# Pairing the SSD decay-broadcast matmuls across two PSUM banks and reordering the chunk jobs around them

A Trainium2 kernel in raw Bass, reviewed for correctness before it was run.

## The reference

~~~python
import math
import jax
import jax.numpy as jnp
from jax import lax
import numpy as np
D_MODEL = 1024
BATCH = 1
SEQ = 256
DEPTH = 1
DEC_BATCH = 8
DEC_SEQ = 1
PAST_LEN = 256
PAGE_SIZE = 128
N_HEADS = 16
N_KV_HEADS = 8
HEAD_DIM = 64
ATT_WIDTH = N_HEADS * HEAD_DIM
KV_WIDTH = N_KV_HEADS * HEAD_DIM
Q_BLOCK = 128
FORGET_BIAS_INIT = 3.0
SSM_EXPAND = 2
D_INNER = SSM_EXPAND * D_MODEL
SSM_HEAD_DIM = 64
SSM_HEADS = D_INNER // SSM_HEAD_DIM
SSM_GROUPS = 4
D_STATE = 128
CONV_WIDTH = 4
CONV_DIM = D_INNER + 2 * SSM_GROUPS * D_STATE
SSD_CHUNK = 128
N_EXPERTS = 16
N_EXPERT_GROUPS = 4
EXPERTS_PER_GROUP = N_EXPERTS // N_EXPERT_GROUPS
TOP_K = 2
D_FF_EXPERT = D_MODEL // 2
IN_SIZES = (ATT_WIDTH, KV_WIDTH, KV_WIDTH, N_HEADS, D_INNER, CONV_DIM, SSM_HEADS, D_MODEL, D_MODEL)
IN_DIM = ATT_WIDTH + 2 * KV_WIDTH + N_HEADS + D_INNER + CONV_DIM + SSM_HEADS + 2 * D_MODEL
EPS = 1e-6
kernel_name = 'fox_ssd_gated_moe_adaln_decode_step'
def _block(n, size):
    return size if n % size == 0 else n
def split_cols(p, sizes):
    out, o = [], 0
    for s in sizes:
        out.append(p[..., o:o + s])
        o += s
    return out
def rms_norm(x, g):
    xf = x.astype(jnp.float32)
    y = xf * lax.rsqrt(jnp.mean(xf * xf, axis=-1, keepdims=True) + EPS)
    return y.astype(x.dtype) * g
def forgetting_attention(q, cf_q, qpos, k, v, cf_k):
    b, lq = q.shape[0], q.shape[1]
    lk = k.shape[1]
    r = N_HEADS // N_KV_HEADS
    blk = _block(lq, Q_BLOCK)
    nb = lq // blk
    qb = q.reshape(b, nb, blk, N_KV_HEADS, r, HEAD_DIM).transpose(1, 0, 2, 3, 4, 5)
    cqb = cf_q.reshape(b, nb, blk, N_KV_HEADS, r).transpose(1, 0, 3, 4, 2)
    pb = qpos.reshape(nb, blk)
    ck = cf_k.reshape(b, lk, N_KV_HEADS, r).transpose(0, 2, 3, 1)
    kpos = jnp.arange(lk)
    scale = HEAD_DIM ** -0.5
    def one_block(args):
        qi, ci, pi = args
        s = jnp.einsum('bqgrd,bkgd->bgrqk', qi, k).astype(jnp.float32) * scale
        s = s + ci[..., :, None] - ck[..., None, :]
        s = jnp.where(kpos[None, :] <= pi[:, None], s, -jnp.inf)
        p = jax.nn.softmax(s, axis=-1).astype(v.dtype)
        return jnp.einsum('bgrqk,bkgd->bqgrd', p, v)
    o = lax.map(one_block, (qb, cqb, pb))
    return o.transpose(1, 0, 2, 3, 4, 5).reshape(b, lq, ATT_WIDTH)
def ssd_scan(xs, dt, a, bm, cm, s0, chunk):
    b, l, g, r, p = xs.shape
    nc = l // chunk
    ch = lambda t: t.reshape((b, nc, chunk) + t.shape[2:])
    xd = ch(xs * dt[..., None])
    acs = jnp.cumsum(ch(dt * a), axis=2)
    bm, cm = ch(bm), ch(cm)
    tri = jnp.tril(jnp.ones((chunk, chunk), dtype=bool))[:, :, None, None]
    seg = acs[:, :, :, None] - acs[:, :, None, :]
    lmat = jnp.exp(jnp.where(tri, seg, -jnp.inf))
    cb = jnp.einsum('bctgn,bcsgn->bctsg', cm, bm)
    y_diag = jnp.einsum('bctsg,bctsgr,bcsgrp->bctgrp', cb, lmat, xd)
    decay_end = jnp.exp(acs[:, :, -1:] - acs)
    st = jnp.einsum('bcsgn,bcsgr,bcsgrp->cbgrpn', bm, decay_end, xd)
    cdec = jnp.exp(acs[:, :, -1]).transpose(1, 0, 2, 3)
    def step(s, inp):
        st_c, d_c = inp
        return s * d_c[..., None, None] + st_c, s
    s_fin, s_prev = lax.scan(step, s0, (st, cdec))
    y_off = jnp.einsum('bctgn,bctgr,cbgrpn->bctgrp', cm, jnp.exp(acs), s_prev)
    return (y_diag + y_off).reshape(b, l, g, r, p), s_fin
def mamba2_branch(z, xbc, dtr, ssm0, conv0, w):
    b, l = xbc.shape[0], xbc.shape[1]
    r = SSM_HEADS // SSM_GROUPS
    f32 = jnp.float32
    xa = jnp.concatenate([conv0.astype(xbc.dtype), xbc], axis=1)
    conv = w['conv_b'] + sum(xa[:, i:i + l] * w['conv_w'][i] for i in range(CONV_WIDTH))
    conv_new = xa[:, xa.shape[1] - (CONV_WIDTH - 1):]
    u = jax.nn.silu(conv)
    xs, bm, cm = split_cols(u, (D_INNER, SSM_GROUPS * D_STATE, SSM_GROUPS * D_STATE))
    xs = xs.reshape(b, l, SSM_GROUPS, r, SSM_HEAD_DIM).astype(f32)
    bm = bm.reshape(b, l, SSM_GROUPS, D_STATE).astype(f32)
    cm = cm.reshape(b, l, SSM_GROUPS, D_STATE).astype(f32)
    dt = jax.nn.softplus(dtr.astype(f32) + w['dt_bias'].astype(f32)).reshape(b, l, SSM_GROUPS, r)
    a = -jnp.exp(w['a_log'].astype(f32)).reshape(SSM_GROUPS, r)
    s0 = ssm0.astype(f32).reshape(b, SSM_GROUPS, r, SSM_HEAD_DIM, D_STATE)
    y, s_fin = ssd_scan(xs, dt, a, bm, cm, s0, _block(l, SSD_CHUNK))
    y = y + w['d_skip'].astype(f32).reshape(SSM_GROUPS, r)[..., None] * xs
    y = y.reshape(b, l, D_INNER) * jax.nn.silu(z.astype(f32))
    yg = y.reshape(b, l, SSM_GROUPS, D_INNER // SSM_GROUPS)
    yg = yg * lax.rsqrt(jnp.mean(yg * yg, axis=-1, keepdims=True) + EPS)
    y = yg.reshape(b, l, D_INNER).astype(z.dtype) * w['g_ssm']
    s_new = s_fin.reshape(b, SSM_HEADS, SSM_HEAD_DIM, D_STATE).astype(z.dtype)
    return y, s_new, conv_new
def grouped_moe(h, w_router, b_router, w_gate, w_up, w_down):
    shp = h.shape
    t = h.reshape(-1, shp[-1])
    f32 = jnp.float32
    logits = (t @ w_router).astype(f32) + b_router.astype(f32)
    probs = jax.nn.softmax(logits, axis=-1)
    pg = probs.reshape(-1, N_EXPERT_GROUPS, EXPERTS_PER_GROUP)
    gsel = jnp.argmax(jnp.max(pg, axis=-1), axis=-1)
    pin = jnp.take_along_axis(pg, gsel[:, None, None], axis=1)[:, 0]
    vals, idx = lax.top_k(pin, TOP_K)
    wts = vals / jnp.sum(vals, axis=-1, keepdims=True)
    eid = gsel[:, None] * EXPERTS_PER_GROUP + idx
    comb = jnp.sum(jax.nn.one_hot(eid, N_EXPERTS, dtype=f32) * wts[..., None], axis=1)
    act = jax.nn.silu(jnp.einsum('td,edf->tef', t, w_gate)) * jnp.einsum('td,edf->tef', t, w_up)
    act = act * comb.astype(act.dtype)[..., None]
    y = jnp.einsum('tef,efd->td', act, w_down)
    return y.reshape(shp)
def layer(x, c, past, ssm0, conv0, w, w_router, b_router):
    b, l = x.shape[0], x.shape[1]
    mod = jax.nn.silu(c) @ w['w_mod'] + w['b_mod']
    sh1, sc1, gt1, sh2, sc2, gt2 = [m[:, None, :] for m in jnp.split(mod, 6, axis=-1)]
    h = rms_norm(x, w['g_norm1']) * (1 + sc1) + sh1
    proj = h @ w['w_in']
    q, k, v, fl, z, xbc, dtr, ga, gb = split_cols(proj, IN_SIZES)
    q = rms_norm(q.reshape(b, l, N_HEADS, HEAD_DIM), w['g_q'])
    k = rms_norm(k.reshape(b, l, N_KV_HEADS, HEAD_DIM), w['g_k'])
    v = v.reshape(b, l, N_KV_HEADS, HEAD_DIM)
    logf = jax.nn.log_sigmoid(fl.astype(jnp.float32) + w['b_f'].astype(jnp.float32))
    if past is None:
        k_all, v_all, lf_all = k, v, logf
    else:
        k_all = jnp.concatenate([past[0].astype(k.dtype), k], axis=1)
        v_all = jnp.concatenate([past[1].astype(v.dtype), v], axis=1)
        lf_all = jnp.concatenate([past[2].astype(jnp.float32), logf], axis=1)
    cf = jnp.cumsum(lf_all, axis=1)
    qpos = (k_all.shape[1] - l) + jnp.arange(l)
    o_att = forgetting_attention(q, cf[:, cf.shape[1] - l:], qpos, k_all, v_all, cf)
    y_ssm, ssm_new, conv_new = mamba2_branch(z, xbc, dtr, ssm0, conv0, w)
    m = jax.nn.sigmoid(ga) * (o_att @ w['w_pa']) + jax.nn.sigmoid(gb) * (y_ssm @ w['w_pb'])
    x = x + gt1 * (m @ w['w_o'])
    h2 = rms_norm(x, w['g_norm2']) * (1 + sc2) + sh2
    x = x + gt2 * grouped_moe(h2, w_router, b_router, w['w_gate'], w['w_up'], w['w_down'])
    return x, (k, v, logf.astype(x.dtype), ssm_new, conv_new)
def setup_inputs(seed: int = 0) -> dict:
    key = jax.random.key(seed)
    ks = iter(jax.random.split(key, 48))
    f32 = jnp.float32
    n_pages = PAST_LEN // PAGE_SIZE
    n_pool = (DEC_BATCH * n_pages * 5 + 3) // 4
    def nrm(shape, scale):
        return jax.random.normal(next(ks), shape, f32) * scale
    x_prompt = nrm((BATCH, SEQ, D_MODEL), 1.0)
    x_sample = nrm((DEC_BATCH, DEC_SEQ, D_MODEL), 1.0)
    cache_k = nrm((DEPTH, n_pool, PAGE_SIZE, N_KV_HEADS, HEAD_DIM), 1.0)
    cache_v = nrm((DEPTH, n_pool, PAGE_SIZE, N_KV_HEADS, HEAD_DIM), 1.0)
    cache_logf = jax.nn.log_sigmoid(FORGET_BIAS_INIT + nrm((DEPTH, n_pool, PAGE_SIZE, N_HEADS), 1.0))
    state_ssm = nrm((DEPTH, DEC_BATCH, SSM_HEADS, SSM_HEAD_DIM, D_STATE), 0.1)
    state_conv = nrm((DEPTH, DEC_BATCH, CONV_WIDTH - 1, CONV_DIM), 1.0)
    perm = jax.random.permutation(next(ks), n_pool)
    page_table = perm[:DEC_BATCH * n_pages].reshape(DEC_BATCH, n_pages).astype(jnp.int32)
    c_prompt = nrm((BATCH, D_MODEL), 1.0)
    c_sample = nrm((DEC_BATCH, D_MODEL), 1.0)
    w_mod = nrm((DEPTH, D_MODEL, 6 * D_MODEL), 0.5 * D_MODEL ** -0.5)
    b_mod = nrm((DEPTH, 6 * D_MODEL), 0.02)
    g_norm1 = 1.0 + nrm((DEPTH, D_MODEL), 0.05)
    g_norm2 = 1.0 + nrm((DEPTH, D_MODEL), 0.05)
    w_in = nrm((DEPTH, D_MODEL, IN_DIM), D_MODEL ** -0.5)
    b_f = FORGET_BIAS_INIT + nrm((DEPTH, N_HEADS), 0.5)
    g_q = 1.0 + nrm((DEPTH, HEAD_DIM), 0.05)
    g_k = 1.0 + nrm((DEPTH, HEAD_DIM), 0.05)
    conv_w = nrm((DEPTH, CONV_WIDTH, CONV_DIM), CONV_WIDTH ** -0.5)
    conv_b = nrm((DEPTH, CONV_DIM), 0.02)
    dt0 = jnp.exp(jax.random.uniform(next(ks), (DEPTH, SSM_HEADS), f32, math.log(1e-3), math.log(1e-1)))
    dt_bias = dt0 + jnp.log(-jnp.expm1(-dt0))
    a_log = jnp.log(jax.random.uniform(next(ks), (DEPTH, SSM_HEADS), f32, 1.0, 16.0))
    d_skip = 1.0 + nrm((DEPTH, SSM_HEADS), 0.1)
    g_ssm = 1.0 + nrm((DEPTH, D_INNER), 0.05)
    w_pa = nrm((DEPTH, ATT_WIDTH, D_MODEL), ATT_WIDTH ** -0.5)
    w_pb = nrm((DEPTH, D_INNER, D_MODEL), D_INNER ** -0.5)
    w_o = nrm((DEPTH, D_MODEL, D_MODEL), D_MODEL ** -0.5)
    w_router = nrm((D_MODEL, N_EXPERTS), D_MODEL ** -0.5)
    b_router = nrm((N_EXPERTS,), 0.01)
    w_gate = nrm((DEPTH, N_EXPERTS, D_MODEL, D_FF_EXPERT), D_MODEL ** -0.5)
    w_up = nrm((DEPTH, N_EXPERTS, D_MODEL, D_FF_EXPERT), D_MODEL ** -0.5)
    w_down = nrm((DEPTH, N_EXPERTS, D_FF_EXPERT, D_MODEL), D_FF_EXPERT ** -0.5)
    return {'x_prompt': x_prompt, 'x_sample': x_sample, 'cache_k': cache_k, 'cache_v': cache_v,
            'cache_logf': cache_logf, 'state_ssm': state_ssm, 'state_conv': state_conv,
            'page_table': page_table, 'c_prompt': c_prompt, 'c_sample': c_sample,
            'w_mod': w_mod, 'b_mod': b_mod, 'g_norm1': g_norm1, 'g_norm2': g_norm2, 'w_in': w_in,
            'b_f': b_f, 'g_q': g_q, 'g_k': g_k, 'conv_w': conv_w, 'conv_b': conv_b,
            'dt_bias': dt_bias, 'a_log': a_log, 'd_skip': d_skip, 'g_ssm': g_ssm,
            'w_pa': w_pa, 'w_pb': w_pb, 'w_o': w_o, 'w_router': w_router, 'b_router': b_router,
            'w_gate': w_gate, 'w_up': w_up, 'w_down': w_down}
def reference(x_prompt, x_sample, cache_k, cache_v, cache_logf, state_ssm, state_conv, page_table,
              c_prompt, c_sample, w_mod, b_mod, g_norm1, g_norm2, w_in, b_f, g_q, g_k, conv_w, conv_b,
              dt_bias, a_log, d_skip, g_ssm, w_pa, w_pb, w_o, w_router, b_router, w_gate, w_up, w_down):
    bp = x_prompt.shape[0]
    db = x_sample.shape[0]
    yp, ys = x_prompt, x_sample
    kp, vp, lp, sp, cp = [], [], [], [], []
    kq, vq, lq, sq, cq = [], [], [], [], []
    for l in range(DEPTH):
        w = dict(w_mod=w_mod[l], b_mod=b_mod[l], g_norm1=g_norm1[l], g_norm2=g_norm2[l], w_in=w_in[l],
                 b_f=b_f[l], g_q=g_q[l], g_k=g_k[l], conv_w=conv_w[l], conv_b=conv_b[l],
                 dt_bias=dt_bias[l], a_log=a_log[l], d_skip=d_skip[l], g_ssm=g_ssm[l],
                 w_pa=w_pa[l], w_pb=w_pb[l], w_o=w_o[l], w_gate=w_gate[l], w_up=w_up[l], w_down=w_down[l])
        ssm_zero = jnp.zeros((bp, SSM_HEADS, SSM_HEAD_DIM, D_STATE), x_prompt.dtype)
        conv_zero = jnp.zeros((bp, CONV_WIDTH - 1, CONV_DIM), x_prompt.dtype)
        yp, st = layer(yp, c_prompt, None, ssm_zero, conv_zero, w, w_router, b_router)
        kp.append(st[0]); vp.append(st[1]); lp.append(st[2]); sp.append(st[3]); cp.append(st[4])
        past = (cache_k[l][page_table].reshape(db, -1, N_KV_HEADS, HEAD_DIM),
                cache_v[l][page_table].reshape(db, -1, N_KV_HEADS, HEAD_DIM),
                cache_logf[l][page_table].reshape(db, -1, N_HEADS))
        ys, st = layer(ys, c_sample, past, state_ssm[l], state_conv[l], w, w_router, b_router)
        kq.append(st[0]); vq.append(st[1]); lq.append(st[2]); sq.append(st[3]); cq.append(st[4])
    return (yp, ys,
            jnp.stack(kp), jnp.stack(vp), jnp.stack(lp), jnp.stack(sp), jnp.stack(cp),
            jnp.stack(kq), jnp.stack(vq), jnp.stack(lq), jnp.stack(sq), jnp.stack(cq))
_drawn_inputs = setup_inputs
def setup_inputs(seed=0):
    import zlib
    import numpy as np
    out = dict(_drawn_inputs(seed))
    spreads = {}
    factors = {'g_q': 6.185, 'b_router': 4.135}
    for name, (base, spread) in spreads.items():
        noise = np.random.default_rng([zlib.crc32(name.encode()), seed]).standard_normal(out[name].shape)
        drawn = base * np.exp(spread * noise) if base else spread * noise
        out[name] = jnp.asarray(drawn.astype(out[name].dtype))
    for name, factor in factors.items():
        out[name] = (out[name] * factor).astype(out[name].dtype)
    return out
~~~

## The kernel before

This version failed with a data race:

~~~text
PsumBankConflict: PSUM bank conflict (core 0): PE WRITE(bank4) and the earlier PE WRITE(bank4) both use PSUM bank 4, partitions 0-31, and nothing orders them: the earlier instruction is PE instruction #1101 and engine PE is only synchronized with PE instructions through #1076. PSUM collision: two Tensor Engine matmuls from different row tiles (stationary operands at SBUF partitions 0 and 64, tiling mode 32x128) write the same PSUM bank quadrant (partitions 0-127 and 0-127) without ordering. The PE array runs different row tiles of one tiling mode concurrently; on trn2 this is NRT error 1004 (PSUM_COLLISION) at 4 or more fp32 columns per matmul and silently wrong sums at 1-2 columns. Order the two with a semaphore wait, or put them on different banks. (neuron-cc's scheduler fences such pairs, in a pass concourse does not run; Tile serializes the accesses to each PSUM bank.)
Prior Instruction I-6797 :  PE Matmult wait:S[bank_read4]>=22 out=[dt.float32@bank4_set:[[512, 128], [1, 128]]] in=[dt.float32@cums_set:[[256, 32], [1, 128]], dt.float32@identity_set:[[128, 32], [0, 128]]] start_tensor_calc=True stop_tensor_calc=True tile_size=(32, 128) tile_position=(0, 0) 
Current Instruction I-6798 :  PE Matmult out=[dt.float32@bank4_set+128:[[512, 128], [1, 128]]] in=[dt.float32@cums_set+16384:[[256, 32], [1, 128]], dt.float32@identity_set+8257:[[128, 32], [0, 128]]] start_tensor_calc=True stop_tensor_calc=True tile_size=(32, 128) tile_position=(64, 0) 
~~~

Parts that the change does not touch are left out, as marked.

~~~python
import concourse.bass as bass
from concourse import mybir
from contextlib import ExitStack
F32 = mybir.dt.float32
BF16 = mybir.dt.bfloat16
I32 = mybir.dt.int32
ALU = mybir.AluOpType
ACT = mybir.ActivationFunctionType
AX = mybir.AxisListType
D = 1024
NP, NS = 256, 8
T = NP + NS
NC = NS + 1
KD = D // 128
NH, NKV, HD = 16, 8, 64
PAGE, NPG = 128, 2
KVW = NKV * HD
DI, SH, SG, NST = 2048, 32, 4, 128
CD = DI + 2 * SG * NST
NCB = CD // 128
NXB = DI // 128
HB = SH + NH
NE, EPG, NG, FF = 16, 4, 4, 512
EPS = 1e-6
COL_K, COL_V, COL_F = D, D + KVW, D + 2 * KVW
COL_Z = COL_F + NH
COL_X = COL_Z + DI
COL_DT = COL_X + CD
COL_G = COL_DT + SH
IN_DIM = COL_G + 2 * D
TOK = [(0, 128), (128, 128), (256, NS)]
SW = 256
SLOT = KD * SW
NSLOT = 6
NBANK = 7
BLK = 64
XW = 3 + NP + 4 * NS
XO = XW - 3
def build(nc, t):
    ctx = ExitStack()
    with ctx:
        def sb(name, shape, dt=F32):
            return ctx.enter_context(nc.sbuf_tensor(name, shape, dt))
        def sem(name):
            return ctx.enter_context(nc.semaphore(name))
# ... lines 46 to 49 left out
        gsc = sb("norm_gain", [128, KD, NC])
        ident = sb("identity", [128, 128])
        nident = sb("neg_identity", [64 + HB, HB])
        ntri = sb("neg_triangle", [128, 3 * 128 + 1])
# ... lines 54 to 82 left out
        fd = sb("dt_logf", [HB, T])
        acsT = sb("cums", [64 + HB, NP])
        ex = sb("expand_in", [SH, 2 * NS + 1])
        tokc = sb("token_cols", [128, 7 * 32])
# ... lines 87 to 95 left out
        ARENA = 14848
# ... lines 97 to 159 left out
        def rows3(o, n=NE):
            return mr[:, o:o + 3 * n].rearrange("p (a e) -> p a e", a=3)
        lg, o1, o2, eq, lm, rk1, cmb = (rows3(48 * i) for i in range(7))
        og = rows3(336, 4)
        tokw = rows3(348, 1 + NE)
        shw = mr[:, 400:432].rearrange("p (w e) -> p w e", w=2)
        rw = [mr[:, 432 + 4 * i:435 + 4 * i] for i in range(8)]
        cnt = mr[:, 464:464 + NE]
        thc = mr[:, 480:484]
        idf = mr[:, 484:492]
        wsl = mr[:, 492:500]
        rstd = mr[:, 500:503]
        past = mr[:, 503:504]
        idx = sb("token_rows", [128, NE // 2], I32)
        asb = sb("assigned_bf", [128, 3, NE], BF16)
        rounds_sb = sb("rounds", [1, 1], I32)
        ysb = zsS[:].rearrange("p c b -> p (c b)")[:, 0:KD * NS].rearrange("p (c b) -> p c b", c=KD)
        ygs = zsS[:].rearrange("p c b -> p (c b)")[:, KD * NS:2 * KD * NS].rearrange("p (c b) -> p c b", c=KD)
        yout = yq[:, 0:3 * D].rearrange("p (a d) -> p a d", a=3)
        banks = [ctx.enter_context(nc.psum_tensor(f"bank{i}", [128, 512], F32)) for i in range(8)]
        sbank = banks[7]
        jobs = [("cT",), ("vecs",)] + [("xt", a, f) for a in range(3) for f in range(2)]
        jobs += [("ssq", 0), ("mod", 1), ("modt", 1), ("cst", 0), ("cst", 1), ("mod", 0), ("modt", 0), ("fd",)]
        jobs += [("k", i) for i in range(4)] + [("ft",)] + [("kn", i) for i in range(4)]
        jobs += [("q", i) for i in range(4)] + [("qn", i) for i in range(4)]
        jobs += [("q", i) for i in range(4, 8)] + [("qn", i) for i in range(4, 8)]
        jobs += [("v", i) for i in range(4)]
        jobs += [("kt", a) for a in range(3)] + [("vt", a) for a in range(3)]
        for c in range(8):
            jobs += [("s", c, 0), ("s", c, 1), ("xbc", 3 * c), ("sc", c, 0), ("sc", c, 1), ("sk", c, 0), ("sk", c, 1),
                     ("xbc", 3 * c + 1), ("pt", c, 0), ("pt", c, 1), ("xbc", 3 * c + 2), ("ss", c), ("o2", c)]
            if c % 2:
                jobs += [("mod", 2 + c // 2), ("modt", 2 + c // 2)]
        jobs += [("sp",), ("so", 0), ("sx", 0)] + [("z", i) for i in range(4)] + [("so", 1), ("sx", 1)]
        jobs += [("bs", 0), ("bs", 1), ("exp",)]
        jobs += [("bt", a) for a in range(2)]
        fill = {(0, 1): [("z", 4)], (0, 2): [("z", 5)], (0, 3): [("z", 6), ("ct", 0)], (0, 4): [("z", 7), ("ct", 1)],
                (0, 5): [("z", 8), ("ct", 2)], (0, 6): [("z", 9), ("ct", 3)], (0, 7): [("z", 10)], (1, 0): [("z", 11)],
                (1, 1): [("z", 12)], (1, 2): [("ct", 4)], (1, 3): [("z", 13)], (1, 4): [("z", 14)], (1, 5): [("ct", 5)],
                (1, 6): [("z", 15)]}
        for a in range(2):
            jobs += [("xs", a, g) for g in range(4)]
            if a == 1:
                jobs += [("s1", g) for g in range(4)]
            jobs += [("cb", a)]
            for b in range(8):
                jobs += [("ab", a, b)] + fill.get((a, b), [])
                if b >= 2:
                    jobs += [("y", a, b - 2)]
            jobs += [("y", a, 6), ("y", a, 7)]
        jobs += [("fs", i) for i in range(4)]
        merge = [("g", i) for i in range(16)] + [("pa", i) for i in range(8)]
        for g in range(SG):
            merge.insert(1 + 3 * g, ("yp", g))
        for i, j in enumerate(merge):
            if i % 3 == 2 and i // 3 < NS:
                jobs += [("ssm", i // 3)]
            jobs += [j]
        jobs += [("sw",), ("shr", 0), ("shr", 1), ("yn",)]
        jobs += [("pb", i) for i in range(8)]
        for i in range(8):
            jobs += [("o", i)]
            if i:
                jobs += [("lg", i - 1)]
            if i == 5:
                jobs += [("hx", a, 0) for a in range(3)]
        jobs += [("lg", 7)] + [("hx", a, 1) for a in range(3)] + [("rk",)]
        late = [("yt", a, f) for f in range(2) for a in range(2)] + [("yt", 2, f) for f in range(2)]
        NOBANK = {"ss", "ssm", "sc", "lg"}
        bank_of, at_bank = {}, [0] * NBANK
        for n, j in enumerate([j for j in jobs + late if j[0] not in NOBANK]):
            b = n % NBANK if j not in late else (2, 3, 4, 0, 1, 5)[late.index(j)]
            at_bank[b] += 1
            bank_of[j] = (b, at_bank[b])
        at_moe = [0] * NBANK
        for j in jobs:
            if j in bank_of:
                at_moe[bank_of[j][0]] += 1
        bank_filled = [sem(f"bank_filled{i}") for i in range(NBANK)]
        bank_read = [sem(f"bank_read{i}") for i in range(NBANK)]
        def slots_of(j):
            k = j[0]
            if k == "mod":
                return [("mod", 4 * j[1] + i) for i in range(4)]
            if k in ("q", "k", "v", "xbc", "z", "g"):
                base = {"q": 0, "k": COL_K, "v": COL_V, "xbc": COL_X, "z": COL_Z, "g": COL_G}[k]
                return [("in", base + SW * (j[1] // 2))]
            if k in ("pa", "o"):
                return [(k, j[1] // 2)]
            if k == "pb":
                return [(k, j[1] // 2, 0), (k, j[1] // 2, 1)]
            return []
        loads, last_user = [], {}
        for j in jobs:
# ... lines 254 to 262 left out
        for s in loads:
            user = min(i for i, j in enumerate(jobs) if s in slots_of(j))
            if s in side_home:
                slot_at[s], arrived_at[s], before[s] = side_home[s], 16, None
                continue
            r = next(r for r in order if r < 4 or user not in narrow)
            order = [i for i in order if i != r] + [r]
            if user in narrow:
                order = [i for i in order if i < 4] + [4, 5]
            slot_count[r] += 16 * (4 if s[0] == "pa" else 1)
            slot_at[s], arrived_at[s] = r, slot_count[r]
            before[s] = held_by.get(r)
            if r >= 4 and user < narrow[0]:
                z_over[r] = s
            held_by[r] = s
# ... lines 278 to 282 left out
        def slot(s):
            r = slot_at[s]
            home = ring[:, r * SLOT:(r + 1) * SLOT] if r < NSLOT else \
                (attT[:].rearrange("p c t -> p (c t)")[:, 0:SLOT] if r == NSLOT else
                 u[:, 12:24, :].rearrange("p c t -> p (c t)")[:, 0:SLOT])
            return home.rearrange("p (k n) -> p k n", k=KD)
# ... lines 289 to 394 left out
        def stepper(eng, own):
            n = {}
            def link(ins, s=own):
                n[s.name] = n.get(s.name, 0) + 1
                ins.then_inc(s, 1)
                eng.wait_ge(s, n[s.name])
            return link
        def filled(eng, j):
            b, n = bank_of[j]
            eng.wait_ge(bank_filled[b], n)
            return banks[b]
        def release(eng, ins, j):
            b, n = bank_of[j]
            ins.then_inc(bank_read[b], 1)
            eng.wait_ge(bank_read[b], n)
        def read_out(eng, j):
            b, n = bank_of[j]
            eng.wait_ge(bank_read[b], n)
        wmod = t["w_mod"].rearrange("o (k p) n -> p (o k) n", p=128)
# ... lines 414 to 429 left out
        NPAIR = NE // 2
        NMS = len(mslot)
# ... lines 432 to 675 left out
        def _(act):
# ... lines 677 to 702 left out
            for j in jobs:
# ... lines 704 to 716 left out
                elif k == "fd":
# ... lines 718 to 722 left out
                    act.wait_ge(fd_sp, 1)
                    act.dma_start(acsT[64:64 + HB, :], acsT[0:HB, :]).then_inc(acs_copied, 16)
                    for c in range(2):
                        cols = slice(128 * c, 128 * c + 128)
# ... lines 727 to 744 left out
                elif k in ("kt", "vt"):
# ... lines 746 to 750 left out
                    dst = t[f"{kind}_prompt" if a < 2 else f"{kind}_sample"].rearrange("o b q h d -> (o b q) (h d)")
                    act.dma_start(dst[t0:t0 + n, :] if a < 2 else dst, o).then_inc(o_k if k == "kt" else o_small, 16)
                elif k == "s":
                    p = j[2]
# ... lines 755 to 837 left out
                elif k == "yn":
                    release(act, fn(sm2[:, 32:64], ps[:, 0:32], ACT.Sqrt, bias=epsc[:], scale=SG / DI), j)
                    act.wait_ge(sh_st, 16)
                    act.dma_start(shb[:, 0, :], sh_d[NS:NC, :].to_broadcast([128, D])).then_inc(shb_in, 16)
                    act.dma_start(shb[0:NS, 1, :], sh_d[0:NS, :]).then_inc(shb_in, 16)
                elif k == "shr":
# ... lines 844 to 885 left out
            def samples_of(it):
                act.wait_ge(samp_added, it + 1)
                for c in range(KD):
                    act.wait_ge(comb_read, it * 8 + (c + 9))
                    fn(ysb[:, c, :], comb_bank(c)[:, NP:T], ACT.Copy).then_inc(samp_read, 1)
            def pair(r, j):
                it = r * NPAIR + j
                act.wait_ge(gate_done, it + 1)
# ... lines 894 to 920 left out
        def _(dve):
# ... lines 922 to 965 left out
            for j in jobs:
# ... lines 967 to 1119 left out
                elif k == "xs":
                    ps, a, g = filled(dve, j), j[1], j[2]
                    dve.wait_ge(o_small, 16 * 5)
                    dt = tokc[:, 32 * a + 8 * g:32 * a + 8 * g + 8].unsqueeze(2).to_broadcast([128, 8, HD])
                    release(dve, v.tensor_tensor(xd[:, a, 512 * g:512 * g + 512].rearrange("p (h d) -> p h d", h=8),
                                                 ps.rearrange("p (h d) -> p h d", h=8), dt, ALU.mult), j)
                elif k == "cb":
                    ps = filled(dve, j)
                    release(dve, v.tensor_tensor(cbm, ps.rearrange("p (g k) -> p g k", g=SG),
                                                 triu[:].unsqueeze(1).to_broadcast([128, SG, 128]), ALU.mult), j)
                elif k == "ab":
                    ps, a, b = filled(dve, j), j[1], j[2]
                    if a == 0 and b == 0:
                        dve.wait_ge(bs_out, 16)
                    for i in range(4):
                        h = 4 * b + i
                        if i == 0 and a == 1:
                            dve.wait_ge(et_ready, b + 1)
                        ins = v.tensor_scalar(wd[:, b % 3, 128 * i:128 * i + 128], ps[:, 128 * i:128 * i + 128],
# ... lines 1139 to 1160 left out
                elif k == "ssm":
# ... lines 1162 to 1173 left out
                    if b == NS - 1:
                        state_sum(b)
                        dx = exo[:, :, 16:17].to_broadcast([128, NXB, NS])
                        ys = yT[:, :, NP:T]
                        link(v.tensor_tensor(exo[:, :, 0:NS], u[:, 0:NXB, NP:T], dx, ALU.mult))
# ... lines 1179 to 1191 left out
                elif k == "yn":
                    read_out(dve, j)
                    link(v.reciprocal(sm2[:, 32:64], sm2[:, 32:64]))
                    link(v.tensor_tensor(yT[:, :, NP:T], yT[:, :, NP:T],
                                         vec[:, 64:64 + NXB].unsqueeze(2).to_broadcast([128, NXB, NS]), ALU.mult))
                    for g in range(SG):
                        y4 = yT[:, 4 * g:4 * g + 4, NP:T]
                        r4 = sm2[:, 32 + NS * g:40 + NS * g].unsqueeze(1).to_broadcast([128, 4, NS])
                        ins = v.tensor_tensor(y4, y4, r4, ALU.mult)
                    link(ins, y_ready)
# ... lines 1202 to 1217 left out
                elif k == "sw":
# ... lines 1219 to 1222 left out
                    link(gain(32, 56), gsc_ready)
                elif k == "lg" and j[1] == KD - 1:
                    dve.wait_ge(sd_ready, 1)
                    link(v.reciprocal(rstd[:, 0:2], rw[0][:, 0:2]), rstd_ready)
# ... lines 1227 to 1231 left out
                    route()
                elif k == "hx" and j[2] == 1:
                    ps, a, n = filled(dve, j), j[1], TOK[j[1]][1]
                    dve.wait_ge(shb_in, 32)
# ... lines 1236 to 1239 left out
                elif k == "rk":
# ... lines 1241 to 1244 left out
                    link(v.tensor_reduce(rw[0][0:1, 0:1], cnt[0:1, :], AX.X, ALU.max))
                    link(v.tensor_scalar(thc[0:1, :], thr[:], rw[0][0:1, 0:1], None, ALU.is_lt))
                    link(v.tensor_reduce(rw[1][0:1, 0:1], thc[0:1, :], AX.X, ALU.add))
                    link(v.tensor_scalar(rounds_sb[:], rw[1][0:1, 0:1], 1.0, None, ALU.add), rk_ready)
                    dve.wait_ge(rk_exp, 1)
                    link(v.tensor_scalar(rw[6], rw[5], 1.0, None, ALU.add))
                    link(v.reciprocal(rw[6], rw[6]))
                    link(v.tensor_tensor(rw[7], rw[5], rw[6], ALU.mult))
                    link(v.tensor_tensor(cmb, o1, rw[6].unsqueeze(2).to_broadcast([128, 3, NE]), ALU.mult))
                    link(v.tensor_tensor(o2, o2, rw[7].unsqueeze(2).to_broadcast([128, 3, NE]), ALU.mult))
                    link(v.tensor_tensor(tokw[:, :, 1:1 + NE], cmb, o2, ALU.add), tokw_ready)
            def select(r, j):
                for a, (t0, n) in enumerate(TOK):
                    ins = v.tensor_tensor(sel[0:n, a, :].rearrange("p (e s) -> p e s", e=2),
                                          iota[0:n].unsqueeze(1).to_broadcast([n, 2, BLK]),
                                          rk1[0:n, a, 2 * j:2 * j + 2].unsqueeze(2).to_broadcast([n, 2, BLK]),
                                          ALU.is_equal)
                ins.then_inc(sel_ready, 1)
# ... lines 1263 to 1281 left out
                v.tensor_tensor(ygs, ysb, modT[:, 40:48, 0:NS], ALU.mult).then_inc(samp_gated, 1)
                dve.wait_ge(samp_gated, it + 1)
                v.tensor_tensor(xT[:, :, NP:T], xT[:, :, NP:T], ygs, ALU.add).then_inc(samp_added, 1)
            rounds = dve.value_load(rounds_sb[0:1, 0:1], min_val=1, max_val=5)
            dve.wait_ge(tokrow_ready, 1)
            dve.sem_inc(comb_read, 8)
            with dve.Fori(0, rounds) as r:
                dve.wait_ge(rk_shift, r + 1)
                select(r, 0)
                tokens_of(r, 0)
                select(r, 1)
                tokens_of(r, 1)
                select(r, 2)
                for j in range(NPAIR):
                    multiply(r * NPAIR + j)
                    v.tensor_scalar(selT[:, j % 2, :], tokrow, idf[:, j:j + 1], wsl[:, j:j + 1],
                                    ALU.is_equal, ALU.mult).then_inc(selT_ready, 1)
                    if j + 2 < NPAIR:
                        tokens_of(r, j + 2)
                    if j + 3 < NPAIR:
                        select(r, j + 3)
                    if j:
                        combined(r * NPAIR + (j - 1))
                combined(r * NPAIR + (NPAIR - 1))
                v.tensor_scalar(rk1, rk1, -float(BLK), None, ALU.add).then_inc(rk_shift, 1)
        @block.tensor
        def _(pe):
            mm, tr = nc.tensor.matmul, nc.tensor.transpose
            pe.sem_inc(b7_filled, 1)
            pe.sem_inc(xf_filled, 1)
            pe.sem_inc(comb_filled, 1)
            def start(j):
                b, n = bank_of[j]
                if n > 1:
                    pe.wait_ge(bank_read[b], n - 1)
                return banks[b]
            def done(ins, j):
                ins.then_inc(bank_filled[bank_of[j][0]], 1)
            def landed(s):
                pe.wait_ge(slot_full[slot_at[s]], arrived_at[s])
            def flip(out, x):
                k = x.shape[0]
                return tr(out, x, ident[0:k, 0:k])
            for j in jobs:
                k = j[0]
                ps = start(j) if j in bank_of and (k != "s" or j[2] == 0) else None
                if k == "cT":
                    pe.wait_ge(consts, 1)
                    pe.wait_ge(cond_ready, 1)
                    for c in range(KD):
                        ins = flip(ps[:, NC * c:NC * c + NC], crow[0:NC, 128 * c:128 * c + 128])
                elif k == "vecs":
                    pe.wait_ge(small_in, 16 * 6)
                    flip(ps[:, 0:104], vrow[0:104, 0, :])
                    ins = flip(ps[:, 104:200], vrow[0:96, 1, :])
                elif k == "mod":
                    read_out(pe, ("cT",))
                    for i in range(4):
                        landed(("mod", 4 * j[1] + i))
                    for c in range(KD):
                        for i in range(4):
                            ins = mm(ps[32 * i:32 * i + 32, 0:SW], cT[:, c, :], slot(("mod", 4 * j[1] + i))[:, c, :],
                                     start=c == 0, stop=c == KD - 1, tile_position=(0, 32 * i))
                elif k == "modt":
                    read_out(pe, ("mod", j[1]))
                    for q in range(2):
                        ins = flip(ps[:, 128 * q:128 * q + 128], mrow[:, 128 * q:128 * q + 128])
                elif k == "xt":
                    a, f, n = j[1], j[2], TOK[j[1]][1]
                    pe.wait_ge(x_in, 48)
                    for q in range(4):
                        c = 4 * f + q
                        ins = flip(ps[:, n * q:n * q + n], xin[0:n, a, 128 * c:128 * c + 128])
                elif k == "ssq":
                    pe.wait_ge(consts, 3)
                    for c in range(KD):
                        pe.wait_ge(sq_ready, c + 1)
                        ins = mm(ps[:, 0:T], onesf[:], u[:, c, :], start=c == 0, stop=c == KD - 1)
                elif k == "cst":
                    pe.wait_ge(st_in, 16)
                    for q in range(12):
                        c = 12 * j[1] + q
                        ins = flip(ps[:, 24 * q:24 * q + 24], csin[0:24, 128 * c:128 * c + 128])
                elif k == "fd":
                    pe.wait_ge(late_in, 16 * 12)
                    pe.wait_ge(h_samples, 1)
                    for c in range(KD):
                        pe.wait_ge(h_ready, c + 1)
                        ins = mm(ps[0:HB, 0:T], wfd[:, c, :], hT[:, c, :], start=c == 0, stop=c == KD - 1)
                elif k == "ft":
                    pe.wait_ge(fd_e, 1)
                    for a, (t0, n) in enumerate(TOK):
                        ins = flip(ps[0:n, HB * a:HB * a + HB], fd[:, t0:t0 + n])
                    for i, x in enumerate((acsT[0:SH, 0:128], acsT[0:SH, 128:256], fdw[0:SH, 1, 0:128],
                                           fdw[0:SH, 1, 128:256], fdw[0:SH, 2, 0:128])):
                        ins = flip(ps[:, 144 + 32 * i:176 + 32 * i], x)
                elif k in ("q", "k", "v", "xbc", "z", "g"):
                    s, h = slots_of(j)[0], j[1] % 2
                    landed(s)
                    for c in range(KD):
                        if k == "q":
                            for x in range(2):
                                o = HD * (2 * x + h)
                                ins = mm(ps[64 * x:64 * x + 64, 0:T], slot(s)[:, c, o:o + HD], hT[:, c, :],
                                         start=c == 0, stop=c == KD - 1, tile_position=(0, 64 * x))
                            continue
                        w = slot(s)[:, c, 128 * h:128 * h + 128]
                        ins = mm(ps[:, 0:T], w, hT[:, c, :], start=c == 0, stop=c == KD - 1)
                elif k in ("kn", "qn"):
                    pe.wait_ge(qk_sq, 1 if k == "kn" else 2 + j[1] // 4)
                    ins = mm(ps[:, 0:T], blk[:], u[:, j[1] % 4, :], start=True, stop=True)
                elif k == "kt":
                    t0, n = TOK[j[1]]
# ... lines 1395 to 1402 left out
                elif k == "s":
                    if j[2] == 1:
                        continue
                    c = j[1]
                    m, s = c // 2, c % 2
                    pair = [ps, start(("s", c, 1))]
                    pe.wait_ge(acs_copied, 16)
                    pe.wait_ge(qk_ready, 3)
                    pe.wait_ge(fd_e, 1)
                    for q0, lo, n in ((0, 0, 128), (128, 128, 256)):
                        for p in range(2):
                            r = slice(64 * p, 64 * p + 64)
                            mm(pair[p][:, lo:lo + n], qkT[r, c, q0:q0 + 128], qkT[r, 8 + m, 0:n], start=True, stop=False)
                        for p in range(2):
                            h = 4 * m + 2 * p + s
                            hr = slice(64 * p + SH, 64 * p + HB)
                            neg = nident[hr, SH + h:SH + h + 1].to_broadcast([NH, 128])
                            ins = mm(pair[p][:, lo:lo + n], neg, acsT[hr, 0:n], start=False, stop=True)
                            if lo:
                                done(ins, ("s", c, p))
                    continue
                elif k == "pt":
                    p = j[2]
# ... lines 1426 to 1428 left out
                elif k == "o2":
                    c = j[1]
                    for p in range(2):
                        read_out(pe, ("pt", c, p))
                    for lo, a, q, first, last in ((0, 0, 0, True, True), (128, 0, 128, True, False), (128, 1, 256, False, True)):
                        for p in range(2):
                            g = 2 * (c // 2) + p
# ... lines 1436 to 1442 left out
                elif k == "ss":
# ... lines 1444 to 1448 left out
                    for m in range(4):
                        o = 128 * (4 * b + m)
                        mm(sbank[:, 0:257], qbd[:, o:o + 128], ktb[:, b % 2, m, :], start=b == 0 and m == 0, stop=False)
                    if b == NS - 1:
                        pe.wait_ge(lf_in, 16 * NS * NPG)
                        pe.wait_ge(lfn_ready, 1)
                        mm(sbank[:, 0:257], lfc[:, 0, :], ntri[:, 128:385], start=False, stop=False)
                        mm(sbank[:, 0:257], lfc[:, 1, :], ntri[:, 0:257], start=False, stop=False)
                        mm(sbank[:, 256:257], lfn[0:NS, :], ntri[0:NS, 384:385], start=False, stop=True)\
                            .then_inc(ss_done, 1)
                    continue
                elif k == "sp":
                    pe.wait_ge(sp_ready, 1)
                    for q in range(NPG):
                        flip(ps[:, 128 * q:128 * q + 128], ps_s[:, 128 * q:128 * q + 128])
                    ins = mm(ps[0:NS, 256:384], pnb, ident[:], start=True, stop=True)
                elif k == "so":
                    hf = j[1]
                    read_out(pe, ("sp",))
                    for b in range(4):
                        pe.wait_ge(kv_full[b], 96 + 32 * hf)
                    for q in range(NPG + 1):
                        for bb in range(4):
                            c = 16 * (4 * hf + bb)
                            w, x = ((psT[:, q, c:c + 32], kvr[:, bb, q, :]) if q < NPG else
                                    (pn[0:NS, c:c + 32], vtok[0:NS, 2, :]))
                            ins = mm(ps[32 * bb:32 * bb + 32, :], w, x, start=q == 0, stop=q == NPG,
                                     tile_position=(0, 32 * bb))
                elif k == "sx":
                    read_out(pe, ("so", j[1]))
                    for m in range(4):
                        ins = flip(ps[:, 128 * m:128 * m + 128], otok[:, 128 * m:128 * m + 128])
                elif k == "ct":
                    pe.wait_ge(conv_ready, NCB)
                    for q in range(4):
                        ins = flip(ps[0:27, 128 * q:128 * q + 128], tails[:, 4 * j[1] + q, :])
                elif k == "bs":
                    pe.wait_ge(u_ready, NCB)
                    for q in range(4):
                        ins = flip(ps[0:NS, 128 * q:128 * q + 128], u[:, NXB + 4 * j[1] + q, NP:T])
                elif k == "exp":
                    for c in range(NXB):
                        for h in range(2):
                            w = ident[0:SH, 2 * c + h:2 * c + h + 1].to_broadcast([SH, 64])
                            ins = mm(ps[64 * h:64 * h + 64, 17 * c:17 * c + 17], w, ex[:], start=True, stop=True)
                elif k == "bt":
                    for q in range(4):
                        ins = flip(ps[:, 128 * q:128 * q + 128], u[:, NXB + q, 128 * j[1]:128 * j[1] + 128])
                elif k == "xs":
                    a, g = j[1], j[2]
                    for q in range(4):
                        ins = flip(ps[:, 128 * q:128 * q + 128], u[:, 4 * g + q, 128 * a:128 * a + 128])
                elif k == "s1":
                    g = j[1]
                    read_out(pe, ("bt", 0))
                    pe.wait_ge(xe_ready, 1)
                    ins = mm(ps[:], btok[:, 0, 128 * g:128 * g + 128], xe[:, 0, 512 * g:512 * g + 512],
                             start=True, stop=True)
                elif k == "cb":
                    tk = slice(128 * j[1], 128 * j[1] + 128)
                    for g in range(SG):
                        ins = mm(ps[:, 128 * g:128 * g + 128], u[:, NXB + g, tk], u[:, NXB + SG + g, tk],
                                 start=True, stop=True)
                elif k == "ab":
                    a, b = j[1], j[2]
                    for i in range(4):
                        h, r = 4 * b + i, 64 * (i % 2)
                        ins = mm(ps[:, 128 * i:128 * i + 128], ident[r:r + SH, r + h:r + h + 1].to_broadcast([SH, 128]),
                                 acsT[r:r + SH, 128 * a:128 * a + 128], start=True, stop=True)
                elif k == "y":
                    a, b = j[1], j[2]
                    pe.wait_ge(w_ready, 8 * a + b + 1)
                    read_out(pe, ("xs", a, b // 2))
                    if a == 1:
                        pe.wait_ge(ce_ready, b + 1)
                        read_out(pe, ("s1", 3))
                    for i in range(4):
                        h = 4 * b + i
                        o = ps[64 * (i % 2):64 * (i % 2) + 64, 128 * (i // 2):128 * (i // 2) + 128]
                        ins = mm(o, xd[:, a, 64 * h:64 * h + 64], wd[:, b % 3, 128 * i:128 * i + 128],
                                 start=True, stop=a == 0)
                        if a == 1:
                            ins = mm(o, s1T[:, 64 * h:64 * h + 64], ce[:, b % 3, 128 * i:128 * i + 128],
                                     start=False, stop=True)
                elif k == "fs":
                    i = j[1]
                    pe.wait_ge(xe_ready, 3)
                    read_out(pe, ("bt", 1))
                    for q in range(4):
                        c = 4 * i + q
                        for a in range(2):
                            ins = mm(ps[:, 128 * q:128 * q + 128], xe[:, a, 128 * c:128 * c + 128],
                                     btok[:, a, 128 * i:128 * i + 128], start=a == 0, stop=a == 1)
                elif k in ("ssm", "sc"):
                    continue
                elif k == "sw":
                    for c in range(KD):
                        mm(ps[:, 0:NE], modT[:, 24 + c, NS:NC].to_broadcast([128, 128]), wr[:, c, :],
                           start=c == 0, stop=False)
                    mm(ps[:, 0:NE], onesf[0:1, :], brow[:], start=False, stop=True)
                    for c in range(KD):
                        mm(ps[0:NS, NE:2 * NE], modT[:, 24 + c, 0:NS], wr[:, c, :], start=c == 0, stop=False)
                    ins = mm(ps[0:NS, NE:2 * NE], onesf[0:1, 0:NS], brow[:], start=False, stop=True)
                elif k == "shr":
                    for q in range(4):
                        ins = flip(ps[0:NC, 128 * q:128 * q + 128], modT[:, 24 + 4 * j[1] + q, :])
                elif k == "lg":
                    i = j[1]
                    pe.wait_ge(xgp_ready, i + 1)
                    pe.wait_ge(xgs_ready, i + 1)
                    pe.wait_ge(sq2_ready, i + 1)
                    for a, (t0, n) in enumerate(TOK):
                        mm(sbank[0:n, NE * a:NE * a + NE], hT[:, i, t0:t0 + n], wr[:, i, :], start=i == 0 and a == 0,
                           stop=i == KD - 1, skip_group_check=True)
                        ins = mm(sbank[0:n, 64 + a:65 + a], sqr[:, i % 4, t0:t0 + n], onesf[:, 0:1], start=False,
                                 stop=i == KD - 1, skip_group_check=True)
                    ins.then_inc(lg_done, 1)
                    continue
                elif k == "hx":
                    a, f, (t0, n) = j[1], j[2], TOK[j[1]]
# ... lines 1569 to 1586 left out
                elif k == "yn":
                    pe.wait_ge(y_sq, 1)
                    ins = mm(ps[:, 0:32], onesf[:], sm2[:, 0:32], start=True, stop=True)
                elif k == "pb":
                    i = j[1]
                    for s in slots_of(j):
                        landed(s)
                    for c in range(NXB):
                        if i == 0 and c == 0:
                            pe.wait_ge(y_ready, SG + 1)
                        w = slot(("pb", i // 2, c // KD))[:, c % KD, 128 * (i % 2):128 * (i % 2) + 128]
# ... lines 1598 to 1607 left out
                elif k == "rk":
                    pe.wait_ge(asg_ready, 1)
                    for a in range(4):
                        for b in range(min(a + 1, 3)):
                            n = TOK[b][1]
                            ins = mm(ps[:, NE * a:NE * a + NE], (striu if a == b else onesb)[0:n, :], asb[0:n, b, :],
                                     start=b == 0, stop=b == min(a, 2))
                done(ins, j)
            for b in range(NBANK):
                pe.wait_ge(bank_read[b], at_moe[b])
# ... lines 1618 to 1673 left out
            def combine(r, j):
# ... lines 1675 to 1678 left out
                for c in range(KD):
                    if c % 4 == 0:
                        pe.wait_ge(out_ready, it * 2 + (c // 4 + 2))
                    if c >= 4:
                        pe.wait_ge(samp_read, it * 8 + (c - 2))
                    mm(comb_bank(c)[:, 0:T], outs[:, 128 * c:128 * c + 128], selT[:, j % 2, :], start=True, stop=True)\
                        .then_inc(comb_filled, 1)
            pe.wait_ge(tokrow_ready, 1)
# ... lines 1687 to 1708 left out
            for j in late:
# ... lines 1710 to 1716 left out
                for q in range(4):
                    ins = flip(ps[0:n, 128 * q:128 * q + 128], xT[:, 4 * f + q, t0:t0 + n])
                done(ins, j)
OUTS = [("y_prompt", (1, NP, D)), ("y_sample", (NS, 1, D)), ("k_prompt", (1, 1, NP, NKV, HD)),
        ("v_prompt", (1, 1, NP, NKV, HD)), ("logf_prompt", (1, 1, NP, NH)), ("ssm_prompt", (1, 1, SH, HD, NST)),
        ("conv_prompt", (1, 1, 3, CD)), ("k_sample", (1, NS, 1, NKV, HD)), ("v_sample", (1, NS, 1, NKV, HD)),
        ("logf_sample", (1, NS, 1, NH)), ("ssm_sample", (1, NS, SH, HD, NST)), ("conv_sample", (1, NS, 3, CD))]
def kernel(**inputs):
# ... lines 1725 to 1729 left out
    for name, x in inputs.items():
        a = np.ascontiguousarray(x)
        arrays["in_" + name] = a
        t[name] = nc.dram_tensor("in_" + name, a.shape, mybir.dt.from_np(a.dtype), kind="ExternalInput").ap()
    for name, shape in OUTS:
        t[name] = nc.dram_tensor("out_" + name, shape, F32, kind="ExternalOutput").ap()
    t["h2_scratch"] = nc.dram_tensor("h2_scratch", (T, D), F32, kind="Internal").ap()
    t["sh_scratch"] = nc.dram_tensor("sh_scratch", (NC, D), F32, kind="Internal").ap()
    t["bc_scratch"] = nc.dram_tensor("bc_scratch", (NS, 2 * SG * NST), F32, kind="Internal").ap()
# ... lines 1739 to 1742 left out
~~~

## The change

The per-head broadcast of cumulative decays ("ab") runs 32-row matmuls from row tiles 0 and 64, which the tensor engine can overlap. The change processes two "ab" jobs together, with row tile 0 feeding the first job's bank and row tile 64 feeding the second's, so each bank sees only one row tile. The job list now places the two "ab" jobs side by side, followed by the filler projections and the two "y" jobs that trail by one pair.

~~~diff
--- before.py
+++ after.py
@@ -201,12 +201,14 @@
             jobs += [("xs", a, g) for g in range(4)]
             if a == 1:
                 jobs += [("s1", g) for g in range(4)]
             jobs += [("cb", a)]
-            for b in range(8):
-                jobs += [("ab", a, b)] + fill.get((a, b), [])
-                if b >= 2:
-                    jobs += [("y", a, b - 2)]
+            for b in range(0, 8, 2):
+                jobs += [("ab", a, b), ("ab", a, b + 1)]
+                for q in range(2):
+                    jobs += fill.get((a, b + q), [])
+                    if b >= 2:
+                        jobs += [("y", a, b + q - 2)]
             jobs += [("y", a, 6), ("y", a, 7)]
         jobs += [("fs", i) for i in range(4)]
         merge = [("g", i) for i in range(16)] + [("pa", i) for i in range(8)]
         for g in range(SG):
@@ -1323,9 +1325,9 @@
                 k = x.shape[0]
                 return tr(out, x, ident[0:k, 0:k])
             for j in jobs:
                 k = j[0]
-                ps = start(j) if j in bank_of and (k != "s" or j[2] == 0) else None
+                ps = start(j) if j in bank_of and (k != "s" or j[2] == 0) and (k != "ab" or j[2] % 2 == 0) else None
                 if k == "cT":
                     pe.wait_ge(consts, 1)
                     pe.wait_ge(cond_ready, 1)
                     for c in range(KD):
@@ -1510,12 +1512,20 @@
                         ins = mm(ps[:, 128 * g:128 * g + 128], u[:, NXB + g, tk], u[:, NXB + SG + g, tk],
                                  start=True, stop=True)
                 elif k == "ab":
                     a, b = j[1], j[2]
+                    if b % 2:
+                        continue
+                    pair = [ps, start(("ab", a, b + 1))]
                     for i in range(4):
-                        h, r = 4 * b + i, 64 * (i % 2)
-                        ins = mm(ps[:, 128 * i:128 * i + 128], ident[r:r + SH, r + h:r + h + 1].to_broadcast([SH, 128]),
-                                 acsT[r:r + SH, 128 * a:128 * a + 128], start=True, stop=True)
+                        for q in range(2):
+                            h, r = 4 * (b + q) + i, 64 * q
+                            ins = mm(pair[q][:, 128 * i:128 * i + 128],
+                                     ident[r:r + SH, r + h:r + h + 1].to_broadcast([SH, 128]),
+                                     acsT[r:r + SH, 128 * a:128 * a + 128], start=True, stop=True)
+                            if i == 3:
+                                done(ins, ("ab", a, b + q))
+                    continue
                 elif k == "y":
                     a, b = j[1], j[2]
                     pe.wait_ge(w_ready, 8 * a + b + 1)
                     read_out(pe, ("xs", a, b // 2))
~~~

## The check

The check is the build for the chip, then a run in the instruction-level simulator with its race detector on. The run must end, and the outputs must be finite and agree with the reference within bounds. The ways it can end:

A. it passes
B. a data race: two accesses to the same memory (SBUF, PSUM or DRAM) that nothing orders, a PSUM bank conflict among them
C. a semaphore race: a wait that different increments can meet, or an increment or clear that is not ordered with a wait and can change what the wait sees
D. deadlock or hang: instructions wait on each other for ever, whether the build finds the cycle, the simulator stops, or the run times out
E. NaN or inf turns up in an output or on the way
F. wrong values: finite, but they differ from the reference by more than the check allows
G. a read of memory that was never written or still holds another tile's data, or an access out of bounds
H. the build refuses the kernel: no space, an operand or instruction that the hardware rules do not allow, or a check of the builder such as low-precision accumulation
I. the chip stops the program with an error

## The review, before the run

**PSUM banks of the pair: safe.** `pair = [ps, start(("ab", a, b + 1))]` takes consecutive job numbers. With `n % NBANK` and `NBANK = 7` the two banks always differ. `r = 64 * q` ties row tile 0 to `pair[0]` and row tile 64 to `pair[1]`, so the reported collision is gone. The Trainium skill's PSUM page says that different row tiles must not write one bank and quadrant at once, and here they no longer do. The previous user of each bank is ordered by `pe.wait_ge(bank_read[b], n - 1)`.

**Semaphore counts: safe.** The odd job is skipped by `if b % 2: continue`, and its `start` is suppressed at the top of the loop. `done` fires once per job at `i == 3`. The bare `continue` avoids the common `done(ins, j)`. The total number of bank jobs is unchanged, so `at_moe`, the later banks and `late` keep their values.

**Operands: safe.** For q = 1, `ident[64:96, 64 + h]` with h ≤ 31 is in range and selects row h. `acsT[64:96]` is the copy that PE already awaited through `acs_copied` in "s". DVE reads column block i of each bank as head `4 * b + i`, which matches `h = 4 * (b + q) + i`.

**Bank-wait deadlock: none seen.** The second `start` waits for a job earlier in every engine's list. The relative order of the "z" jobs is unchanged, so the weight ring should not notice.

**The `wd` ring: least trust.** `wd` has three slots. DVE writes `wd[:, b % 3, ...]` in "ab" b, and PE reads `wd[:, b % 3, ...]` in "y" b. The visible DVE code from `elif k == "ab":` to the `tensor_scalar` has only these waits: `filled(dve, j)`, `bs_out` for the first job, and `et_ready` when a == 1. None names "y".

In the old order, PE ran ab b, then y b-2. When ab b was filled, y b-3 had already gone through PE. The Trainium skill's TensorE page says that matmuls finish in program order. So `bank_filled` of ab b also proved that the slot's last reader was done. The three slots rested on that order.

The new order for a = 0 is: ab0, ab1, z4, ab2, ab3, z5, y0, z6, ct0, y1, ab4, ab5, and so on.
- ab2 writes slot 2, which is fresh.
- ab3 writes slot 0. Its reader y0 now comes after ab3 on PE.
- DVE needs only `bank_filled` of ab3 before overwriting slot 0. PE's y0 needs `w_ready >= 1`.
- Neither wait orders the DVE write of ab3 against the PE read of y0.

The same happens for every odd b ≥ 3: ab5 against y2, and ab7 against y4. Even b stays covered; for example ab4 follows y1. Two jobs being produced while two await consumption need four slots, and the diff leaves `% 3` everywhere. For a = 1, `ce[:, b % 3, ...]` has the same shape, though its writer is not shown.

Between ab2 and ab3 the DVE job list holds nothing that could pick up y0's completion. `release` waits on DVE's own read of the bank. Only an extra wait at the tail of the omitted "ab" lines, on "y" or on an increment that covers it, could rescue this. The old order did not need one.

If the omitted part waited on a "y" release made by DVE itself, this would be a hang. If the detector missed the pair, ab3's weights could enter y0 and give wrong values. The detector should see the unordered access at the first such pair, in chunk 0, before any output is compared.

**Numerics.** The arithmetic is unchanged.

Chances: A 6%, B 84%, C 1%, D 4%, E 1%, F 3%, G 0.5%, H 0.5%, I 0%.

Forecast: B

## The result

The version failed with a data race.

~~~text
RaceCondition: Single-core race (core 0)
WRITE(arena) without proper synchronization with prior op READ(arena) which is PE instruction #1133, but this WRITE is only synchronized with PE instructions through #1124.
Prior Instruction I-6839 :  PE Matmult wait:S[bank_read6]>=22 out=[dt.float32@bank3_set:[[512, 64], [1, 128]]] in=[dt.float32@arena_set+11776:[[14848, 128], [1, 128]], dt.float32@arena_set:[[14848, 128], [1, 64]]] start_tensor_calc=True stop_tensor_calc=True tile_size=(128, 64) tile_position=(0, 0) 
Current Instruction I-4113 : DVE TensorScalarPtr wait:S[bank_filled1]>=24 out=[dt.float32@arena_set+11776:[[14848, 128], [1, 128]]] in=[dt.float32@bank1_set:[[512, 128], [1, 128]], dt.float32@token_cols_set+76:[[224, 128], [1, 1]], 0] op0=AluOpType.subtract reverse0=False op1=AluOpType.min reverse1=False apply_transpose=False is_tensor_scalar_addr=False is_scalar_tensor_tensor=False is_tensor_tensor_scan=False negate_second_output=False 
~~~

## The repair

A later version passed the same check. Against the failing version:

~~~diff
--- before.py
+++ after.py
@@ -1125,18 +1125,20 @@
                     dt = tokc[:, 32 * a + 8 * g:32 * a + 8 * g + 8].unsqueeze(2).to_broadcast([128, 8, HD])
                     release(dve, v.tensor_tensor(xd[:, a, 512 * g:512 * g + 512].rearrange("p (h d) -> p h d", h=8),
                                                  ps.rearrange("p (h d) -> p h d", h=8), dt, ALU.mult), j)
                 elif k == "cb":
                     ps = filled(dve, j)
                     release(dve, v.tensor_tensor(cbm, ps.rearrange("p (g k) -> p g k", g=SG),
                                                  triu[:].unsqueeze(1).to_broadcast([128, SG, 128]), ALU.mult), j)
                 elif k == "ab":
                     ps, a, b = filled(dve, j), j[1], j[2]
+                    if b > 2 and b % 2:
+                        filled(dve, ("y", a, b - 3))
                     if a == 0 and b == 0:
                         dve.wait_ge(bs_out, 16)
                     for i in range(4):
                         h = 4 * b + i
                         if i == 0 and a == 1:
                             dve.wait_ge(et_ready, b + 1)
                         ins = v.tensor_scalar(wd[:, b % 3, 128 * i:128 * i + 128], ps[:, 128 * i:128 * i + 128],
                                               tokc[:, 64 + 32 * a + h:65 + 32 * a + h], 0.0, ALU.subtract, ALU.min)
                     release(dve, ins, j)
~~~

## Why

**The fault.** The change put both jobs of a pair ahead of the "y" jobs that trail them: `jobs += [("ab", a, b), ("ab", a, b + 1)]`, then the fills and `("y", a, b + q - 2)`. The weight buffer kept three slots. DVE writes `wd[:, b % 3, ...]` in "ab" b, and PE reads `wd[:, b % 3, ...]` in "y" b.

In the old order PE ran ab2, fill, y0, ab3. The wait of DVE's ab3 on `bank_filled` therefore also covered y0, because y0 stood before ab3 in PE's stream. In the new order PE runs ab2 and ab3 interleaved, then z5, then y0. The filling of ab3's bank now says nothing about y0. ab3 writes slot 3 % 3 = 0, which is the slot y0 reads.

**The message counted out.** The DVE write takes its scalar at `token_cols_set+76`. The code uses column `64 + 32 * a + h`, so a = 0 and h = 12, which is ab3 with i = 0. The PE read takes `arena_set+11776` as moving operand and `arena_set` offset 0, 64 columns wide, as stationary operand. That is `xd` for h = 0, so it is the first matmul of y0. The equal offset 11776 is slot 0 of `wd`.

The instruction numbers agree. In the earlier failure PE #1101 was the first matmul of ab0: its partner I-6798 reads `identity_set+8257`, which is row 64, column 65, so h = 1. Nothing before ab0 moved. Counting matmuls from there:
- ab0 and ab1 take #1101 to #1108.
- z4 takes #1109 to #1116.
- ab2 and ab3 take #1117 to #1124.
- z5 takes #1125 to #1132.
- y0 starts at #1133.

The wait `bank_filled1>=24` is ab3's own, and it reaches exactly #1124, the last matmul of ab3. The read at #1133 is nine matmuls later. By the printed waits, ab5 against y2 and ab7 against y4 are unordered in the same way. Chunk 1 has the same order of "ab" and "y" jobs, but there DVE also waits on `et_ready`, whose setter is left out, so its pairs are not settled. Even b stays covered: ab4 follows y1 on PE, and ab6 follows y3.

**The repair.** The two added lines are the whole printed difference:

`if b > 2 and b % 2:`
`filled(dve, ("y", a, b - 3))`

For b = 3, 5 and 7 DVE now waits until the `bank_filled` increment of y0, y2 or y4 has arrived. That increment sits on the last matmul of the "y" job, through the common `done(ins, j)`, so all four reads of the slot have finished. This cures the hazard: it adds the missing order between reader and writer. The slot count, the job order and the paired matmuls stay as they were. That the repaired version passes with the pairing untouched also shows that the earlier bank conflict is gone. It shows as well that the new wait closes no cycle.

**Not settled.** The buffer `ce` is also read at `b % 3` in chunk 1, and its writer is in lines left out. The passing run shows it ordered after the repair, but not by which wait. Four slots would be another way to keep the new order; that is not run, and the room for it in the arena is not shown. Whether the values would have come out wrong in the failing version is not shown either, since the run stopped at the race.

## On a chip

Very likely yes: DVE could overwrite slot 0 with ab3's differences while y0 has yet to read it, and y0 would then multiply by wrong weights with no error raised. This rests on the race message and the printed code, which show no wait between the two, and on the Trainium skill's "Trainium Architecture — The Big Picture", which says the engines run independently and unsynchronised access to one memory is a real hazard. How often the timing would lose on silicon is not shown.

## The review in hindsight

The review was right, and it named the pair the tool reported: "Neither wait orders the DVE write of ab3 against the PE read of y0." The deciding step was to write out both PE orders and ask what ab3's `bank_filled` wait proved in each. That showed that, in the old order, y b-3 standing before ab b had protected the three slots of `wd`.

One statement is too strong: "Two jobs being produced while two await consumption need four slots". The passing version keeps `% 3` and adds a wait on the older "y" for odd b, so three slots suffice if the writer waits. The review's own remark that even b stays covered already pointed to that smaller remedy.

The clearance of the banks and counts held: the paired matmuls pass unchanged in the repaired version.

## What to carry to other kernels

When jobs are reordered to cure a conflict in one memory, list every rotating buffer those jobs touch and ask which wait proved that the last reader of a slot was done. A wait on a PE matmul's completion also covers the matmuls that stand earlier in PE's stream, and this cover can be lost when the order changes though no wait is edited. Write out the new order until every slot has been written again, on odd and on even trips. Where the cover is lost, add an explicit wait on the reader's completion before the slot is written again.
